# A change to a kernel

A Trainium2 kernel in Tile. Each change is traced through the code before it is run; then its result is given, and at the end why.

## The inputs

From the reference program:

~~~python
D_MODEL = 2048
BATCH = 1
SEQ = 512
DEPTH = 1
HG_HEADS = 8
HG_DK = 128
HG_DV = 128
HG_WIDTH = HG_HEADS * HG_DK
HG_CHUNK = 64
AT_HEADS = 16
AT_KV_HEADS = 4
AT_HEAD_DIM = 64
AT_GROUP = AT_HEADS // AT_KV_HEADS
AT_WIDTH = AT_HEADS * AT_HEAD_DIM
KV_WIDTH = AT_KV_HEADS * AT_HEAD_DIM
WINDOW = 128
BLOCK = 128
N_BUCKETS = 32
MAX_EXACT = N_BUCKETS // 2
MAX_DISTANCE = 128
D_FF = 4 * D_MODEL
N_BRANCH = 2
EPS = 1e-6
NEG_INF = -1e30
IN_WIDTH = 4 * HG_WIDTH + AT_WIDTH + 2 * KV_WIDTH + N_BRANCH * D_MODEL
IN_OFFSETS = (
    HG_WIDTH,
    2 * HG_WIDTH,
    3 * HG_WIDTH,
    4 * HG_WIDTH,
    4 * HG_WIDTH + AT_WIDTH,
    4 * HG_WIDTH + AT_WIDTH + KV_WIDTH,
    4 * HG_WIDTH + AT_WIDTH + 2 * KV_WIDTH,
    4 * HG_WIDTH + AT_WIDTH + 2 * KV_WIDTH + D_MODEL,
)
kernel_name = "hgrn2_swa_sink_gated_hybrid_block"
_first_inputs = setup_inputs
_narrow_inputs = setup_inputs
~~~

The reference program's inputs, by name, type and shape:

~~~text
x: float32 [1, 512, 2048]
c: float32 [1, 2048]
w_ada: float32 [1, 2048, 12288]
b_ada: float32 [1, 12288]
norm1_g: float32 [1, 2048]
norm2_g: float32 [1, 2048]
w_in: float32 [1, 2048, 9728]
hg_lb_logits: float32 [2, 1024]
hg_out_norm_g: float32 [1, 128]
q_norm_g: float32 [1, 64]
k_norm_g: float32 [1, 64]
attn_sinks: float32 [1, 16]
rel_bias_table: float32 [32, 16]
w_branch_hg: float32 [1, 1024, 2048]
w_branch_attn: float32 [1, 1024, 2048]
w_out: float32 [1, 2048, 2048]
w_ff1: float32 [1, 2048, 8192]
w_ff2: float32 [1, 8192, 2048]
~~~

## The kernel

This version passes the check below. Parts that the changes do not touch are left out, as marked.

~~~python
import math
from contextlib import ExitStack
import numpy as np
import concourse.bass as bass
import concourse.tile as tile
from concourse import mybir
from concourse._compat import with_exitstack
F32 = mybir.dt.float32
F32R = mybir.dt.float32r
AF = mybir.ActivationFunctionType
ALU = mybir.AluOpType
AX = mybir.AxisListType
PSUM = bass.MemoryType.PSUM
P = 128
T = 512
D = 2048
KT = 16
NH = 8
EPS = 1e-6
G0 = 12
HELD = (0, 2, 4, 8)
GF = 4
AHEAD = 2
PACE = 1.35
NACC = 3
NMX = 5
NADA = 12
FIRST = ("ident", "adaT")
FILL = 288
SKEW = (1, 3)
NDV = 4
SCH = ((0,), (1,), (2, 3), (4, 5), (), ())
BUFS = {"A": 32, "O": 25, "C": 16, "T": 6, "L": 5, "ada": 3, "raw": 3, "wt": 4, "B": 32, "S": 2}
WT = 7 * 2 * P
MLP = ("B", "S")
MID = ("O", "L")
class Plan:
    def __init__(self):
        self.clk = {"PE": 0.0, "DVE": 0.0, "ACT": 0.0}
        self.last = 0.0
        self.gens = []
        self.live = {}
    def op(self, eng, ns):
        now = self.clk["PE"]
        t = max(self.clk[eng], now if eng != "PE" else 0.0) + ns
        self.clk[eng] = t
        self.last = max(self.last, t + 200.0)
    def spawn(self, gen, rank=1):
        self.gens.append([rank, len(self.gens), 0.0, gen])
        self.gens.sort(key=lambda e: (e[0], e[1]))
    def drive(self, lag=2500.0):
        progress = True
        while progress:
            progress = False
            for e in list(self.gens):
                now = self.clk["PE"]
                if e[2] > now or max(self.clk["DVE"], self.clk["ACT"]) > now + (lag if e[0] < 9 else 1000.0):
                    continue
                self.last = now
# ... lines 60 to 62 left out
                except StopIteration:
                    self.gens.remove(e)
                    r = None
                progress = progress or r != "wait"
                if r != "wait":
                    break
    def until(self, cond):
        n = 0
        while not cond():
            self.drive()
            if not cond():
                self.clk["PE"] += 200.0
            n += 1
            assert n < 5000, "stuck"
@with_exitstack
def tile_block(ctx, tc, xT, cT, wada1, wada2, badaT, g1T, g2T, wg0, win, wbat, wbhg, wout, wfg, wfp, wst,
               wff2, lbT, hggT, qgT, kgT, sinks, table, ident_d, mask_d, onehot_d, neg_d, outT):
    nc = tc.nc
    pl = Plan()
    PE, G, SP = nc.tensor, nc.gpsimd, nc.sync
    fst = ctx.enter_context(tc.tile_pool(name="fst", bufs=1))
    act = ctx.enter_context(tc.tile_pool(name="act", bufs=1))
    cst = ctx.enter_context(tc.tile_pool(name="cst", bufs=1))
    tiny = ctx.enter_context(tc.tile_pool(name="tiny", bufs=1))
    psA = ctx.enter_context(tc.tile_pool(name="psA", bufs=NACC, space=PSUM))
    psM = ctx.enter_context(tc.tile_pool(name="psM", bufs=NMX, space=PSUM))
    dram = ctx.enter_context(tc.tile_pool(name="dram", bufs=1, space=bass.MemoryType.DRAM))
    cst.tile([P, FILL], F32, name="fill")
    late = ctx.enter_context(ExitStack())
    pools = {"mid": late.enter_context(tc.tile_pool(name="mid", bufs=1))}
    def home(tag):
        return pools["mlp"] if tag in MLP else pools["mid"] if tag in MID else act
    uid = [0]
    def nm(s):
        uid[0] += 1
        return f"{s}_{uid[0]}"
    def free_size(ap):
        n = 1
        for s in ap.shape[1:]:
            n *= s
        return n
    def tt(out, in0, in1, op):
        nc.vector.tensor_tensor(out=out, in0=in0, in1=in1, op=op)
        pl.op("DVE", free_size(out) * 1.04 + 70)
    def stt(out, in0, scalar, in1, op0, op1):
        nc.vector.scalar_tensor_tensor(out=out, in0=in0, scalar=scalar, in1=in1, op0=op0, op1=op1)
        pl.op("DVE", free_size(out) * 1.04 + 70)
    def ts(out, in0, s1, op0, s2=None, op1=None):
        if op1 is None:
            nc.vector.tensor_scalar(out=out, in0=in0, scalar1=s1, scalar2=None, op0=op0)
        else:
            nc.vector.tensor_scalar(out=out, in0=in0, scalar1=s1, scalar2=s2, op0=op0, op1=op1)
        pl.op("DVE", free_size(out) * 0.6 + 70)
    def vcopy(out, in_):
        nc.vector.tensor_copy(out=out, in_=in_)
        pl.op("DVE", free_size(out) * 1.04 + 70)
    tab = [None]
    SETS = {AF.Exp: 6, AF.Ln: 6, AF.Sigmoid: 2}
    def act_set(n):
        if tab[0] != n:
            if n == 6:
                nc.scalar.preload_act_table_set("natural_log_exp_and_others")
            tab[0] = n
            pl.op("ACT", 1283)
    def sact(out, in_, func, **kw):
        need = SETS.get(func)
        c = free_size(out) * 0.833 + 100 + (93 if "accum_out" in kw else 0)
        if need is not None:
            act_set(need)
        nc.scalar.activation(out=out, in_=in_, func=func, **kw)
        pl.op("ACT", c)
    def mm(out, lhsT, rhs, start=True, stop=True):
        PE.matmul(out, lhsT=lhsT, rhs=rhs, start=start, stop=stop)
        pl.op("PE", max(free_size(rhs) / 2.4, 25) * (1 if lhsT.dtype == F32R else 4))
    def tr(out, in_):
        PE.transpose(out=out, in_=in_, identity=ident)
        pl.op("PE", 107)
    def take(tag, shape=None, dt=F32, name=None):
        pl.live[tag] = pl.live.get(tag, 0) + 1
        return home(tag).tile(shape or [P, T], dt, tag=tag, bufs=BUFS[tag], name=nm(name or tag))
    def drop(tag, n=1):
        pl.live[tag] -= n
        assert pl.live[tag] >= 0, tag
    def room(tag, n=1):
        return pl.live.get(tag, 0) + n <= (NMX if tag == "mx" else BUFS[tag])
    def need(tag, n=1):
        while not room(tag, n):
            yield "wait"
    def mx():
        pl.live["mx"] = pl.live.get("mx", 0) + 1
        return psM.tile([P, T], F32, tag="mx", name=nm("mx"))
    def acc():
        return psA.tile([P, T], F32, tag="acc", name=nm("acc"))
    def small(n=4):
        return tiny.tile([P, n], F32, tag="s", bufs=8, name=nm("s"))
    def cload(name, shape, src, dt=F32):
        t = (fst if name in FIRST else cst).tile(shape, dt, name=name)
        G.dma_start(out=t, in_=src)
        return t
    c_sb = cload("c_sb", [P, KT], cT)
    x_t = []
    for kt in range(KT):
        t = take("C")
        SP.dma_start(out=t, in_=xT[:, kt, :])
        x_t.append(t)
    g1_sb = cload("g1_sb", [P, KT], g1T)
    adaT = cload("adaT", [P, 96], badaT)
# ... lines 170 to 181 left out
    mask = cst.tile([P, P], mybir.dt.uint8, name="mask")
    eps = cst.tile([P, 1], F32, name="eps")
    nc.vector.memset(eps, EPS)
    ones = cst.tile([P, P], F32, name="ones")
    nc.vector.memset(ones, 1.0)
    one = ones[:, 0:1]
    sel = cst.tile([P, 1], F32, name="sel")
# ... lines 189 to 191 left out
    bones = cst.tile([P, P], F32, name="bones")
# ... lines 193 to 195 left out
    adaq = cst.tile([P, 16, 4], F32, name="adaq")
    cdram = dram.tile([P, KT], F32, name="cdram")
    cd = cdram[:, :]
    G1 = cst.tile([P, KT], F32, name="G1")
    G2 = cst.tile([P, KT], F32, name="G2")
    c_act = cst.tile([P, KT], F32, name="c_act")
    lb = cst.tile([P, NH], F32, name="lb")
    oml = cst.tile([P, NH], F32, name="oml")
# ... lines 204 to 207 left out
    def split(src, hi, lo):
        sact(hi, src, AF.Copy)
        tt(lo, src, hi.bitcast(F32), ALU.subtract)
    def mm3(ps, whi, wlo, x, first, last):
        mm(ps, whi, x[0], first, False)
        mm(ps, whi, x[1], False, False)
        mm(ps, wlo, x[0], False, last)
    def newton(ps, s, y, w):
        stt(w, ps, EPS / s, w, ALU.add, ALU.mult)
        ts(w, w, -0.5 * s, ALU.mult, 1.5, ALU.add)
        tt(y, y, w, ALU.mult)
    def rstd_g(ps, s, y, w):
        sact(w, ps, AF.Ln, bias=eps, scale=s)
        sact(y, w, AF.Exp, scale=-0.5)
        sact(w, y, AF.Square)
        yield
        newton(ps, s, y, w)
    def run(gen):
        for _ in gen:
            pass
    items = []
    loads = []
    def add_load(src, n):
        loads.append((src, n))
        return len(loads) - 1
    def add_item(ld, c0, w, emit, pre=None, post=None, prep=None):
        items.append((ld, c0, w, emit, pre, post, prep or split_plain))
    def wt():
        return act.tile([P, WT], F32R, tag="wt", bufs=BUFS["wt"], name=nm("wt"))
    def split_plain(raw):
        t = wt()
        hi, lo = t[:, 0:T], t[:, T:2 * T]
        split(raw, hi, lo)
        return hi, lo
    def add_tile(srcs, xs, post, pre=None):
        cell = {}
        nk = 8 * len(srcs)
        for hf, src in enumerate(srcs):
            ld = add_load(src, 1024)
            for q in range(2):
                k0 = hf * 8 + q * 4
                def emit(hi, lo, k0=k0):
                    x = xs(k0 + 4)
                    if k0 == 0:
                        cell["ps"] = acc()
                    for k in range(4):
                        mm3(cell["ps"], hi[:, k * P:(k + 1) * P], lo[:, k * P:(k + 1) * P], x[k0 + k], k0 + k == 0,
                            k0 + k == nk - 1)
                        if k == 1:
                            pl.drive()
                end = k0 + 4 == nk
                add_item(ld, q * T, T, emit, pre if k0 == 0 else None, (lambda: post(cell["ps"])) if end else None)
    def ready(tiles):
        def get(k):
            pl.until(lambda: len(tiles) >= k)
            return tiles
        return get
    def halves(w, n):
        return [w[n, :, 0:1024], w[n, :, 1024:2048]]
    ahead_of = {}
# ... lines 268 to 272 left out
    def pump_loads():
        done = items[state["split"]][0] if state["split"] < len(items) else len(loads)
        while state["load"] < len(loads) and state["load"] < done + BUFS["raw"]:
            src, n = loads[state["load"]]
            if state["load"] in doubled and not room("S") and not room("T", 5):
                return
            raw = act.tile([P, n], F32, tag="raw", bufs=BUFS["raw"], name=nm("raw"))
            if state["load"] in doubled:
                n -= 2 * P
                raw = raw[:, 0:n]
                full, src = src, src[:, 0:n]
            SP.dma_start(out=raw, in_=src)
            if state["load"] in doubled:
                c = 2 * P
                tag = "S" if room("S") else "T"
                s = take(tag)
                SP.dma_start(out=s, in_=src[:, 0:2 * c])
                G.dma_start(out=s.rearrange("p (n c) -> p n c", c=c),
                            in_=full[:, None, 3 * c:4 * c].to_broadcast([P, 2, c]), accum_op=ALU.add)
                raw = (raw, s, tag)
            raws[state["load"]] = raw
            state["load"] += 1
    def pump_splits(upto):
        while state["split"] < min(upto + 1, len(items)):
            ld, c0, w, *_, prep = items[state["split"]]
            wts[state["split"]] = prep(raws[ld][:, c0:c0 + w]) if prep is split_plain else prep(*raws[ld])
            state["split"] += 1
    def step(ahead=AHEAD, drive=True):
        i = state["item"]
        state["item"] += 1
        pump_loads()
        pump_splits(i + ahead_of.get(i, ahead))
        pump_loads()
        _, _, _, emit, pre, post, _ = items[i]
        if pre:
            pre()
        emit(*wts.pop(i))
        if post:
            post()
        if todo:
            todo.pop(0)()
        if drive:
            pl.drive()
    def ada_step(a, raw, kt):
        if kt == 0:
            ts(a, raw, c_act[:, 0:1], ALU.mult)
        else:
            stt(a, raw, c_act[:, kt:kt + 1], a, ALU.mult, ALU.add)
    def ada_cols(a, ps, w):
        for j in range(4):
            mm(ps[:, j:j + 1], a[:, j * P:(j + 1) * P], w)
    def ada_acc():
        return pools["mid"].tile([P, T], F32, tag="aa", bufs=1, name=nm("aa"))
    def ada_rest():
        n = 0
        raw = []
        def fetch(n):
            while len(raw) < min(n + BUFS["ada"], 256):
                t = pools["mid"].tile([P, T], F32, tag="ada", bufs=BUFS["ada"], name=nm("ada"))
                SP.dma_start(out=t, in_=wada2[len(raw)])
                raw.append(t)
        fetch(0)
        for g in range(4):
# ... lines 336 to 353 left out
            for q in range(1, 4):
                tt(t, t, adaq[:, :, q], ALU.add)
            tt(adaT[:, d], t, adaT[:, d], ALU.add)
            yield
    h = []
    ev = {}
    def evac_to(key, tag, func):
        def post(ps):
            pl.until(lambda: room(tag))
            t = take(tag)
            sact(t, ps, func)
            ev[key] = t
        return post
    def evac_silu(key, tag):
        def post(ps):
            pl.until(lambda: room(tag))
            t = take(tag)
            sact(t, ps, AF.Sigmoid)
            tt(t, ps, t, ALU.mult)
            ev[key] = t
        return post
# ... lines 375 to 377 left out
    def start_evac(i, j, ps):
        last = j == KT // 2 - 1
        key = skeys[i]
        if i in HELD:
            if not last:
                return
            src = ps
        else:
            if j == 0:
                sums[i] = take("O")
                sact(sums[i], ps, AF.Copy)
            else:
                tt(sums[i], ps, sums[i], ALU.add)
            drop("mx")
            src = sums[i]
        if last:
            if i < len(akeys):
                if i in HELD:
                    evac_to(key, "O", AF.Copy)(src)
                else:
                    ev[key] = src
                return
            if key[0] in ("q", "g"):
                evac_silu(key, "C")(src)
            else:
                evac_to(key, "C", AF.Copy if key[0] == "v" else AF.Sigmoid)(src)
            if i in HELD[NACC:]:
                drop("mx")
            elif i not in HELD:
                drop("O")
    held = {}
    for j in range(KT // 2):
        for g in range(G0 // 2):
            if g % 2 == 0:
                ld = add_load(wg0[j, g // 2], 1024)
            def emit(hi, lo, j=j, g=g):
                for s in range(2):
                    i = 2 * g + s
                    if i not in HELD:
                        ps = mx()
                    elif j == 0:
                        ps = held[i] = acc() if i in HELD[:NACC] else mx()
                    else:
                        ps = held[i]
                    stop = i not in HELD or j == KT // 2 - 1
                    for k in range(2):
                        c = slice((2 * s + k) * P, (2 * s + k + 1) * P)
                        mm3(ps, hi[:, c], lo[:, c], h[2 * j + k], (i not in HELD or j == 0) and k == 0, stop and k == 1)
                    start_evac(i, j, ps)
            add_item(ld, (g % 2) * T, T, emit)
    n_start = len(items)
    widx = [0]
    def next_win():
        n = widx[0]
        widx[0] += 1
        return halves(win, n)
    hx = ready(h)
    for hd in range(NH):
        if hd == 2:
            for kk in akeys:
                add_tile(next_win(), hx, evac_to((1, kk), "O", AF.Copy))
        for kk in ("f", "q", "v", "g"):
            key = (kk, hd)
            if key in skeys:
                continue
            if kk == "f":
                add_tile(next_win(), hx, evac_to(key, "C", AF.Sigmoid))
            elif kk == "v":
                add_tile(next_win(), hx, evac_to(key, "C", AF.Copy))
            else:
                add_tile(next_win(), hx, evac_silu(key, "C"))
    n_mix = len(items)
    m = {}
    sig = {}
    xb = {0: [], 1: []}
    mg = []
    def gate_post(br, n):
        def post(ps):
            pl.until(lambda: room("T"))
            t = take("T")
            sact(t, ps, AF.Sigmoid)
            sig[br, n] = t
        return post
    def branch_post(br, n):
        def post(ps):
            s = sig.pop((br, n))
            if br == 0:
                pl.until(lambda: room("C"))
                m[n] = take("C")
                tt(m[n], ps, s, ALU.mult)
# ... lines 468 to 475 left out
    def split_raw(src, dst):
        for t in src:
            yield from need("O", 2)
            hi, lo = take("O", dt=F32R), take("O", dt=F32R)
            split(t, hi, lo)
            drop("O")
            dst.append((hi, lo))
            yield
    def split_hg():
        yield from split_raw(ohg, xb[1])
    def split_m():
        for n in range(KT):
            while n not in msdone:
                yield "wait"
            hi, lo = take("A", dt=F32R), take("A", dt=F32R)
            split(m[n], hi, lo)
            drop("C")
            mg.append((hi, lo))
            yield
    msdone = {}
    def gates_done(ps):
        gate_post(1, KT - 1)(ps)
        drop("A", 32)
        pl.spawn(split_m(), 0)
# ... lines 500 to 504 left out
                def post(ps, br=br, n=n - SKEW[br]):
                    branch_post(br, n)(ps)
                    if br == 1:
                        msdone[n] = True
# ... lines 509 to 512 left out
    def xload(n):
        def pre():
            xr[n] = take("T")
            SP.dma_start(out=xr[n], in_=xT[:, n, :])
        return pre
    def out_post(n):
        def post(ps):
# ... lines 520 to 531 left out
            if n == KT - 2:
                pl.until(lambda: not pl.gens)
                late.close()
                pools["mlp"] = late.enter_context(tc.tile_pool(name="mlp", bufs=1))
# ... lines 536 to 541 left out
    HALF = [slice(0, T // 2), slice(T // 2, T)]
# ... lines 543 to 545 left out
    def part(xs, c):
        return xs[0][:, c], xs[1][:, c]
    def out_part(q, c, ps):
        hi, lo = kept[q]
        for k in range(4):
            mm3(ps[:, c], hi[:, k * P:(k + 1) * P], lo[:, k * P:(k + 1) * P], part(mg[4 * q + k], c), q + k == 0,
                q + k == 6)
    def x1_half(c, ps):
        stt(x1[-1][:, c], ps[:, c], adaT[:, 47:48], sqs["x"][:, c], ALU.mult, ALU.add)
        sact(sqs["q"][:, c], x1[-1][:, c], AF.Square)
    def sum_half(c):
        mm(sqs["ps"][:, c], ones, sqs["a"][:, c], True, False)
        mm(sqs["ps"][:, c], ones, sqs["q"][:, c], False, True)
    def norm_half(c):
        run(rstd_g(sqs["ps"][:, c], 1.0 / D, sqs["r"][:, c], sqs["w"][:, c]))
    def make_h2(kt, c=slice(0, T)):
        scale_h2(kt, c)
        shift_h2(kt, c)
    def scale_h2(kt, c=slice(0, T)):
        if kt == len(h2):
            h2.append((take("A", dt=F32R), take("A", dt=F32R)))
        if kt not in bare:
            bare[kt] = take("B")
        t = bare[kt]
        stt(t[:, c], x1[kt][:, c], G2[:, kt:kt + 1], sqs["r"][:, c], ALU.mult, ALU.mult)
    def shift_h2(kt, c=slice(0, T)):
        hi, lo = part(h2[kt], c)
        t = bare[kt]
        b = adaT[:, 48 + kt:49 + kt]
        sact(hi, t[:, c], AF.Identity, bias=b)
        stt(lo, t[:, c], b, hi.bitcast(F32), ALU.add, ALU.subtract)
    def last_start():
        xload(KT - 1)()
        sqs["x"] = xr.pop(KT - 1)
        sqs["ps"] = mx()
        x1.append(take("C"))
        kept.clear()
    def last_emit(q):
        def emit(hi, lo):
            a, b = HALF
            i = state["item"]
            kept.append((hi, lo))
            pl.until(lambda: len(mg) >= 4 * q + 4)
            if q == 0:
                sqs["pa"], sqs["pb"] = acc(), acc()
            out_part(q, a, sqs["pa"])
            if q < 3:
                return
            sqs["q"] = take("T")
            x1_half(a, sqs["pa"])
            drop("A", 32)
            out_part(0, b, sqs["pb"])
            pump_splits(i)
            sum_half(a)
            sqs["r"], sqs["w"] = take("T"), take("T")
            norm_half(a)
            out_part(1, b, sqs["pb"])
            make_h2(0, a)
            pump_splits(i + 1)
            out_part(2, b, sqs["pb"])
            out_part(3, b, sqs["pb"])
            x1_half(b, sqs["pb"])
            drop("T")
            make_h2(1, a)
            kept.clear()
# ... lines 611 to 617 left out
    def first_part(kt, w, c):
        for i in range(GF):
            o = slice(i * P, (i + 1) * P)
            mm3(gf[i][:, c], w[0][:, o], w[1][:, o], part(h2[kt], c), kt == 0 and c.start == 0, kt == KT - 1)
    def first_emit(kt):
        def emit(hi, lo):
            a, b = HALF
            if kt == 0:
                gf.extend(mx() for _ in range(GF))
            if kt >= 4:
                if kt + 3 < KT:
                    scale_h2(kt + 3)
                if kt + 2 < KT:
                    shift_h2(kt + 2)
                first_part(kt, (hi, lo), slice(0, T))
                return
            kept.append((hi, lo))
            first_part(kt, kept[kt], a)
            if kt == 0:
                sum_half(b)
                drop("T", 2)
                make_h2(2, a)
                norm_half(b)
                drop("T")
                drop("mx")
            elif kt == 1:
                make_h2(3, a)
                make_h2(0, b)
                make_h2(1, b)
            elif kt == 2:
                make_h2(2, b)
                make_h2(3, b)
            else:
                for k in range(4):
                    first_part(k, kept[k], b)
                    if k < 2:
                        pump_splits(state["item"] + k)
                        scale_h2(4 + k)
                    if 0 < k < 3:
                        shift_h2(3 + k)
                    if k == 2:
                        scale_h2(6)
        return emit
    def first_post():
        drop("T")
        pl.spawn(first_evac(), 0)
    def first_evac():
        for p in gf:
            ff1_post(0)(p)
            drop("mx")
            yield
    for kt in range(KT):
        if kt % 2 == 0:
            ld = add_load(wfg[kt // 2], 1024)
        if kt in (2, 3):
            ahead_of[len(items)] = 3 - kt
        add_item(ld, (kt % 2) * T, T, first_emit(kt), None, first_post if kt == KT - 1 else None)
    NG = 64 // GF
    a_t = {g: [] for g in range(NG)}
    tb = {}
    sd = cst.tile([P, KT // 2], F32, name="sd")
    def shift_diff():
        sh = adaT[:, 48:64].rearrange("p (j c) -> p j c", c=2)
        tt(sd, sh[:, :, 0], sh[:, :, 1], ALU.subtract)
    def t_sums(j):
        a, b = HALF
        e, o = bare[2 * j], bare[2 * j + 1]
        sb = adaT[:, 49 + 2 * j:50 + 2 * j]
        x, y = take("T"), take("T")
        tt(x[:, a], e[:, b], e[:, a], ALU.subtract)
        stt(x[:, b], x[:, a], sb, o[:, b], ALU.subtract, ALU.subtract)
        stt(y[:, a], e[:, b], sd[:, j:j + 1], o[:, b], ALU.add, ALU.subtract)
        tt(y[:, b], o[:, b], o[:, a], ALU.subtract)
        tt(y[:, b], y[:, b], x[:, a], ALU.subtract)
        drop("B", 2)
        tb[j] = [x, y]
    def t_split(j):
        a, b = HALF
        x, y = tb[j]
        hi, lo = take("B", dt=F32R), take("B", dt=F32R)
        split(y, hi, lo)
        drop("T")
        z = take("B", [P, 2, T // 2], F32R)
        split(x[:, b], z[:, 0, :], z[:, 1, :])
        tb[j] = [x, (z[:, 0, :], z[:, 1, :]), (hi[:, a], lo[:, a]), (hi[:, b], lo[:, b])]
    def t_last(j):
        a, b = HALF
        hi, lo = part(h2[2 * j], b)
        split(tb[j][0][:, a], hi, lo)
        drop("T")
        tb[j][0] = (hi, lo)
    def hidden(r, g):
        hi, lo = take("B", dt=F32R), take("B", dt=F32R)
        split(r, hi, lo)
        drop("T")
        a_t[g].append((hi, lo))
    def relu2(ps):
        r = take("T")
        sact(r, ps, AF.Relu)
        sact(r, r, AF.Square)
        return r
    def ff1_post(g):
        def post(ps):
            hidden(relu2(ps), g)
        return post
    waiting = []
    def split_waiting(g):
        rs = list(waiting)
        waiting.clear()
        if rs:
            todo.append(lambda: [hidden(r, g) for r in rs])
    def ff2_post(g, n):
        def post(ps):
            stt(x1[n], ps, adaT[:, 80 + n:81 + n], x1[n], ALU.mult, ALU.add)
            if g == NG - 1:
                SP.dma_start(out=outT[n], in_=x1[n])
            if n == KT - 1:
                drop("B", 2 * GF)
                split_waiting(g + 1)
        return post
    B22, B11, B12, S1, S3, S2, S4 = range(0, WT, 2 * P)
    def split_seven(raw, s13, tag):
        hi, lo = wt(), wt()
# ... lines 741 to 753 left out
    def seven_pair(p, now):
        g = p // 2
        cell = {}
        def take_banks():
            if now:
                cell["b"] = [mx() for _ in range(4)]
            else:
                cell["b"] = [mx()] + [acc() for _ in range(3)]
        def unit(u):
            def emit(hi, lo):
                a, b = HALF
                if u == 0:
                    take_banks()
                b0, b1, b2, b3 = cell["b"]
                for kp in range(2):
                    j = 2 * u + kp
                    pl.until(lambda: len(tb.get(j, ())) == 4 and isinstance(tb[j][0], tuple))
                    e, o = h2[2 * j], h2[2 * j + 1]
                    t1, t2, t3, t4 = tb[j]
                    first, last = j == 0, j == KT // 2 - 1
                    for ps, c, w, x in ((b0, a, B11, part(e, a)), (b1, a, B12, part(o, a)), (b1, b, S2, t2),
                                        (b2, a, S3, t3), (b2, b, S1, t1), (b3, a, B22, t4), (b3, b, S4, part(o, b))):
                        w += kp * P
                        mm3(ps[:, c], hi[:, w:w + P], lo[:, w:w + P], x, first and c is a,
                            last and (c is b or ps is b0))
            return emit
        def sums1():
            b0, b1, _, _ = cell["b"]
            e1 = cell["e1"] = take("T", [P, 2, T // 2])
            e2 = cell["e2"] = take("T", [P, 2, T // 2])
            sact(e2[:, 0, :], b0[:, HALF[0]], AF.Copy)
            tt(e1, b1.rearrange("p (n c) -> p n c", n=2), e2[:, 0:1, :].to_broadcast([P, 2, T // 2]), ALU.add)
        def sums2():
            e1, e2, b2 = cell["e1"], cell["e2"], cell["b"][2].rearrange("p (n c) -> p n c", n=2)
            tt(e2, e1[:, 1:2, :].to_broadcast([P, 2, T // 2]), b2, ALU.subtract)
            tt(e1[:, 1, :], e2[:, 0, :], b2[:, 1, :], ALU.subtract)
        def sums3():
# ... lines 791 to 804 left out
            else:
                waiting.extend([r0, r1])
        def post():
            todo.extend([sums1, sums2, sums3])
# ... lines 809 to 813 left out
    def ff2_group(g):
        kept2 = {}
        def flush():
            while todo:
                todo.pop(0)()
        for n in range(KT):
# ... lines 820 to 822 left out
            def part2(n, ks):
                hi, lo, ps = kept2[n]
                for k in ks:
                    mm3(ps, hi[:, k * P:(k + 1) * P], lo[:, k * P:(k + 1) * P], a_t[g][k], k == 0, k == 3)
            def emit(hi, lo, n=n, early=early, part2=part2):
                kept2[n] = (hi, lo, mx() if n < 3 and not early or early and n == 3 else acc())
                if not early:
                    pl.until(lambda: len(a_t[g]) == GF)
                    part2(n, range(4))
                    return
                part2(n, range(2))
                if n == 0:
                    flush()
                if n == 3:
                    for m in range(4):
                        part2(m, range(2, 4))
            def post(n=n, early=early):
                for m in range(4) if early else (n,):
                    ff2_post(g, m)(kept2.pop(m)[2])
                    if m == 3 and early or m < 3 and not early:
                        drop("mx")
            if early:
                ahead_of[len(items)] = 3 - n
            elif n == KT - 1 and g < NG - 1:
                ahead_of[len(items)] = 1
            add_item(ld, (n % 2) * T, T, emit, None, post if not early or n == 3 else None)
    def tiles45(i):
        def post(ps):
            waiting.append(relu2(ps))
            if i == 1:
                rest = lambda: None
                todo.append(lambda: (t_last(0), t_last(1)))
                for j in range(2, KT // 2):
                    if j == 6:
                        todo.extend([rest] * (16 - len(todo)))
                    if j > 5:
                        todo.append(lambda j=j: (t_sums(j), t_split(j), t_last(j)))
                    else:
                        todo.extend([lambda j=j: (t_sums(j), t_split(j)), lambda j=j: t_last(j), rest])
        return post
    for i in range(2):
        add_tile(halves(wfp, i), ready(h2), tiles45(i), (lambda: todo.extend(
            [shift_diff, lambda: t_sums(0), lambda: t_split(0), lambda: t_sums(1), lambda: t_split(1)])) if i == 1 else None)
    ff2_group(0)
    for g in range(1, NG):
# ... lines 868 to 871 left out
    def make_lb():
        mxl = small(8)
        tt(mxl, lbl[:, 0, :], lbl[:, 1, :], ALU.max)
        d = tiny.tile([P, 2, NH], F32, tag="s16", bufs=1, name=nm("s16"))
        for r in range(2):
            tt(d[:, r, :], lbl[:, r, :], mxl, ALU.subtract)
        sact(d, d, AF.Exp)
        den = small(8)
        tt(den, d[:, 0, :], d[:, 1, :], ALU.add)
        nc.vector.reciprocal(out=den, in_=den)
        tt(lb, d[:, 0, :], den, ALU.mult)
        ts(oml, lb, -1.0, ALU.mult, 1.0, ALU.add)
        ts(qg_sb, qg_sb, 0.125, ALU.mult)
    rv = dram.tile([16, 383], F32, name="rv")
    rap = rv[:, :]
    def bias_rows():
        psb = mx()
        mm(psb[0:16, 0:383], tab_sb, oneh)
        tt(negc, psb[0:16, 0:383], negc, ALU.add)
        drop("mx")
        G.dma_start(out=rv, in_=negc)
        drop("T", 2)
    def startup():
        nf = [0]
        raw = {}
        def prefetch(n):
            while nf[0] < min(n, 8 * KT):
                j, kt = divmod(nf[0], KT)
                raw[j, kt] = take("O")
                SP.dma_start(out=raw[j, kt], in_=wada1[j, kt])
                nf[0] += 1
        prefetch(NADA)
        ps = mx()
        for kt in range(KT):
            sq = take("T")
            sact(sq, x_t[kt], AF.Square)
            if kt % 2 == 0:
                sq0 = sq
            else:
                tt(sq, sq0, sq, ALU.add)
                mm(ps, ones, sq, kt == 1, kt == KT - 1)
                drop("T", 2)
        c32 = take("L", [P, KT, 32])
        vcopy(c32, c_act[:, :, None].to_broadcast([P, KT, 32]))
        r1, w = take("T"), take("T")
        run(rstd_g(ps, 1.0 / D, r1, w))
        drop("T")
        drop("mx")
        for kt in range(2):
            tt(x_t[kt], x_t[kt], r1, ALU.mult)
        make_lb()
        cell = {}
        def ada_round(j, r):
            nd = NDV if j else 0
            if r == 0:
                cell["ps"] = mx()
                if nd:
                    cell["a"] = ada_acc()
            ps = cell["ps"]
            for g in range(4):
                kt = 4 * r + g
                if kt < nd:
                    ada_step(cell["a"], raw.pop((j, kt)), kt)
                else:
                    mm(ps[32 * g:32 * g + 32, :], c32[:, kt, :], raw.pop((j, kt)), 4 * r == nd, r == 3)
                drop("O")
            prefetch(KT * j + 4 * r + 4 + NADA)
            if r == 3:
                cell["s"] = take("L")
                if nd:
                    stt(cell["s"], ps, sel, cell["a"], ALU.mult, ALU.add)
                else:
                    sact(cell["s"], ps, AF.Copy)
                drop("mx")
        def ada_end(j):
            cell["ps"] = mx()
            ada_cols(cell["s"], cell["ps"], one if NDV and j else sel)
            drop("L")
        def make_h(j):
            c0 = 2 * j
            ps = cell["ps"]
            tt(adaT[:, 16 + c0:18 + c0], ps[:, 2:4], adaT[:, 16 + c0:18 + c0], ALU.add)
            tt(adaT[:, c0:c0 + 2], ps[:, 0:2], adaT[:, c0:c0 + 2], ALU.add)
            drop("mx")
            stt(G1[:, c0:c0 + 2], adaT[:, 16 + c0:18 + c0], 1.0, g1_sb[:, c0:c0 + 2], ALU.add, ALU.mult)
            for kt in (c0, c0 + 1):
                t, s, b = x_t[kt], G1[:, kt:kt + 1], adaT[:, kt:kt + 1]
                hi, lo = take("A", dt=F32R), take("A", dt=F32R)
                if j == 0:
                    sact(hi, t, AF.Identity, scale=s, bias=b)
                    ts(t, t, s, ALU.mult, b, ALU.add)
                    tt(lo, t, hi.bitcast(F32), ALU.subtract)
                else:
                    stt(t, t, s, r1, ALU.mult, ALU.mult)
                    sact(hi, t, AF.Identity, bias=b)
                    stt(lo, t, b, hi.bitcast(F32), ALU.add, ALU.subtract)
                drop("C")
                h.append((hi, lo))
        for r in range(4):
            ada_round(0, r)
            if r == 0:
                pump_loads()
            if r == 2:
                bias_rows()
        pump_splits(1)
        ada_end(0)
        make_h(0)
        for j in range(8):
            if j == 6:
                mask_load()
            for g in range(G0 // 2):
                step(2, drive=False)
                if j < 7:
                    for r in SCH[g]:
                        if r < 4:
                            ada_round(j + 1, r)
                        elif r == 4:
                            ada_end(j + 1)
                        else:
                            make_h(j + 1)
        drop("T")
        drop("L")
    oat = []
    def k_norm(raw):
        yield from need("L", 3)
        yield from need("mx")
# ... lines 998 to 1000 left out
        p2 = mx()
        mm(p2, bones, sq)
        yield
        yield from rstd_g(p2, 1.0 / 64, y, sq)
        drop("mx")
        stt(raw, raw, kg_sb, y, ALU.mult, ALU.mult)
        drop("L", 2)
    def q_rstd(tiles, out):
# ... lines 1009 to 1012 left out
        for t in tiles:
            sqs4.append(take("L"))
            sact(sqs4[-1], t, AF.Square)
            ts(t, t, qg_sb, ALU.mult)
        yield
        for j in range(4):
            mm(p2[32 * j:32 * j + 32, :], bones[:, ::4], sqs4[j])
        drop("L", 4)
        yield
        yield from need("L")
        sq = take("L")
        sact(sq, p2, AF.Copy)
        drop("mx")
        yield
# ... lines 1027 to 1032 left out
        v, y, w = (tiny.tile([P, 32], F32, tag="q32", bufs=3, name=nm("q32")) for _ in range(3))
        ts(v.rearrange("p (n j) -> p n j", j=8), p2.rearrange("p (n j) -> p n j", j=P)[:, :, ::16], 1.0 / 64, ALU.mult,
           EPS, ALU.add)
        drop("mx")
        yield
        sact(y, v, AF.Ln)
        sact(y, y, AF.Exp, scale=-0.5)
# ... lines 1040 to 1045 left out
    def att_unit(c, n, i, st):
        qn, kn, vn, rq, bias, o = st["q"], st["k"], st["vn"], st["rq"][0], st["bias"], st["o"]
# ... lines 1048 to 1074 left out
        for j in range(4):
            L = ls[j // 2][:, j % 2, 0:w]
# ... lines 1077 to 1080 left out
        for j in range(4):
            L = ls[j // 2][:, j % 2, 0:w]
# ... lines 1083 to 1120 left out
        bias = []
# ... lines 1122 to 1128 left out
        def v_nat():
            yield from need("mx")
            pst = mx()
            for n in range(4):
                tr(pst[:, n * P:(n + 1) * P], vT[:, n * P:(n + 1) * P])
            yield
            sact(vT.rearrange("p (n c) -> p n c", c=P), pst.rearrange("p (n c) -> p n c", c=P), AF.Copy)
            drop("mx")
        def part(g):
            yield from g
            fin.append(1)
# ... lines 1140 to 1149 left out
        def unit(n, i):
            yield from att_unit(c, n, i, st)
            st["done"] += 1
# ... lines 1153 to 1163 left out
    def mask_load():
        hgc["m"] = take("L", [P, P], mybir.dt.uint32)
        G.dma_start(out=hgc["m"], in_=mask_d)
    def hg_consts():
        vcopy(mask, hgc["m"])
        drop("L")
        hgc["rmask"] = take("C")
        nc.vector.memset(hgc["rmask"], 1.0)
        nc.vector.memset(hgc["rmask"].rearrange("p (n c) -> p n c", c=64)[:, :, 0:1], 0.0)
        hgc["smz"] = take("C", [P, 4, P])
        nc.vector.memset(hgc["smz"], 0.0)
        hgc["kez"] = take("C", [P, 8, 64])
        nc.vector.memset(hgc["kez"], 0.0)
        hgc["kfree"] = hgc["sfree"] = 0
    def chunks(t):
        return t.rearrange("p (n c) -> p n c", c=64)
    def hgrn(hd):
        def wait(k):
            while (k, hd) not in ev:
                yield "wait"
# ... lines 1184 to 1194 left out
        sact(f2, f2, AF.Ln, scale=2.0 ** 64)
# ... lines 1196 to 1209 left out
        sact(bm, bm, AF.Exp, scale=-1.0)
        sact(bl, bl, AF.Exp, scale=-1.0)
# ... lines 1212 to 1306 left out
        sact(y, y, AF.Exp, scale=-0.5)
# ... lines 1308 to 1322 left out
        t = take("O")
        stt(t, po, hgg_sb, ev["g", hd], ALU.mult, ALU.mult)
        drop("mx")
        drop("C")
        ohg.append(t)
        if hd == NH - 1:
            drop("C", 3)
    ctx.enter_context(tc.manual_schedule())
    startup()
    assert state["item"] == n_start
# ... lines 1333 to 1338 left out
    pl.spawn(ada_rest(), 9)
    while state["item"] < len(items):
        if state["item"] == n_mix:
            pl.until(lambda: len(oat) == 8)
        step()
_HQ, _HF, _HI, _HG, _AQ, _AK, _AV, _GH, _GA = 0, 1024, 2048, 3072, 4096, 5120, 5376, 5632, 7680
def _aq_cols(c, j):
    a, b = _AQ + (8 * c + j) * 64, _AQ + (8 * c + 4 + j) * 64
    return list(range(a, a + 64)) + list(range(b, b + 64))
def _bucket(dist):
    n = np.maximum(dist, 0)
    nf = np.maximum(n, 1).astype(np.float32)
    large = 16 + (np.log(nf / np.float32(16)) / np.float32(math.log(8.0)) * np.float32(16)).astype(np.int32)
    return np.where(n < 16, n, np.minimum(large, 31))
def kernel(**inputs):
    import concourse.bacc as _bacc
    import concourse.tile as _tile
    from concourse.bass_utils import run_bass_kernel_spmd as _run
    I = {k: np.asarray(v) for k, v in inputs.items()}
    cc = np.ascontiguousarray
    def kxn(w):
        k, n = w.shape
        return cc(w.reshape(k // P, P, n // P, P).transpose(2, 1, 0, 3).reshape(n // P, P, k))
    def chans(v):
        return cc(v.reshape(-1, P).T)
    w_ada = I["w_ada"][0]
    a1 = cc(w_ada[:, 0:4096].reshape(KT, P, 2, 8, 256).transpose(3, 0, 1, 2, 4).reshape(8, KT, P, 512))
    a2 = cc(w_ada[:, 4096:].reshape(KT, 4, 32, 4, 16, P).transpose(3, 1, 4, 5, 2, 0).reshape(256, P, T))
    w_in = I["w_in"][0]
    r = lambda a, n=P: list(range(a, a + n))
    att = [[r(_AK + 128 * c), r(_AV + 128 * c)] + [_aq_cols(c, j) for j in range(4)] for c in range(2)]
    tiles = list(att[0])
    for hd in range(NH):
        if hd == 2:
            tiles += att[1]
        tiles += [r(o + 128 * hd) for o in (_HF, _HQ, _HI, _HG)]
    tiles += [r(_GA + 128 * n) for n in range(KT)] + [r(_GH + 128 * n) for n in range(KT)]
    wg0 = cc(w_in[:, sum(tiles[:G0], [])].reshape(8, 2, P, G0 // 4, 4, P).transpose(0, 3, 2, 4, 1, 5)
             .reshape(8, G0 // 4, P, 1024))
    win = kxn(w_in[:, sum(tiles[G0:], [])])
    rows = []
    for c in range(2):
        for j in range(4):
            rows += [q - _AQ for q in _aq_cols(c, j)]
    wbat = kxn(I["w_branch_attn"][0][rows])
    wbhg = kxn(I["w_branch_hg"][0])
    wout = kxn(I["w_out"][0])
    w1 = I["w_ff1"][0]
    wfp = kxn(w1[:, GF * P:6 * P])
    blk = w1.reshape(4, 2, 2, P, 32, 2, P)[:, :, :, :, 3:]
    wst = cc(np.stack([blk[:, :, c, :, :, r] for r, c in ((1, 1), (0, 0), (0, 1), (1, 0))])
             .transpose(4, 1, 3, 0, 2, 5).reshape(29, 4, P, 1024))
    wfg = cc(w1[:, :GF * P].reshape(8, 2, P, GF * P).transpose(0, 2, 1, 3).reshape(8, P, 2 * GF * P))
    wff2 = cc(I["w_ff2"][0].reshape(16, 4, P, 8, 2, P).transpose(0, 3, 2, 4, 1, 5).reshape(16, 8, P, 1024))
    u = np.arange(383)
    dist = u - 127
    valid = (dist >= 0) & (dist < 128)
    onehot = (np.arange(32)[:, None] == _bucket(np.where(valid, dist, 0))[None, :]).astype(np.float32)
    neg = np.where(valid, np.float32(0), np.float32(-1e30))[None, :].repeat(16, 0).astype(np.float32)
    s_i, c_i = np.arange(P)[:, None], np.arange(P)[None, :]
    mask = ((s_i // 64 == c_i // 64) & (s_i <= c_i)).astype(np.uint32)
    arrays = {
        "xT": cc(I["x"][0].T.reshape(KT, P, T).transpose(1, 0, 2)),
        "cT": chans(I["c"][0]),
        "wada1": a1, "wada2": a2,
        "badaT": chans(I["b_ada"][0]),
        "g1T": chans(I["norm1_g"][0]), "g2T": chans(I["norm2_g"][0]),
        "wg0": wg0, "win": win, "wbat": wbat, "wbhg": wbhg, "wout": wout, "wfg": wfg, "wfp": wfp, "wst": wst, "wff2": wff2,
        "lbT": cc(I["hg_lb_logits"].reshape(2, NH, P).transpose(2, 0, 1)),
        "hggT": cc(I["hg_out_norm_g"].reshape(P, 1)),
        "qgT": cc(np.tile(I["q_norm_g"][0], 2).reshape(P, 1)),
        "kgT": cc(np.tile(I["k_norm_g"][0], 2).reshape(P, 1)),
        "sinks": cc(I["attn_sinks"]),
        "table": cc(I["rel_bias_table"]),
        "ident": np.eye(P, dtype=np.float32),
        "mask": mask, "onehot": onehot, "neg": neg,
    }
    nc = _bacc.Bacc("TRN2", target_bir_lowering=False, num_devices=1, dynamic_dma_scratch_size=1024)
    args = [nc.dram_tensor(n, a.shape, mybir.dt.from_np(a.dtype), kind="ExternalInput").ap() for n, a in arrays.items()]
    args.append(nc.dram_tensor("outT", (KT, P, T), F32, kind="ExternalOutput").ap())
    with _tile.TileContext(nc) as tc:
        tile_block(tc, *args)
    r = _run(nc, [arrays], core_ids=[0])
    y = r.results[0]["outT"]
    return cc(np.asarray(y).reshape(D, T).T.reshape(1, T, D))
~~~

## The check

Each version is built for the chip and then run in the instruction-level simulator with its race detector on. The run must end, and the outputs must be finite and agree with the reference within bounds. A version can fail by a data race, a semaphore race, a deadlock, NaN or inf, wrong values, a read of memory that it has not written, or a refusal by the build. The simulator fills memory that was never written with NaN and refuses most reads of bytes that still belong to an earlier tile. Tile gives a tile its slot at its first write; tiles of one tag take their slots in the order in which the code first writes them, while other ready work may be reordered; a deadlock over slots is found when the kernel is built.

## Change 1, to the kernel above

~~~diff
--- before.py
+++ after.py
@@ -29,6 +29,7 @@
 FILL = 288
 SKEW = (1, 3)
 NDV = 4
+SCH0 = ((), (), (0, 1), (2, 3), (4, 5), ())
 SCH = ((0,), (1,), (2, 3), (4, 5), (), ())
 BUFS = {"A": 32, "O": 25, "C": 16, "T": 6, "L": 5, "ada": 3, "raw": 3, "wt": 4, "B": 32, "S": 2}
 WT = 7 * 2 * P
@@ -75,7 +76,7 @@
             n += 1
             assert n < 5000, "stuck"
 @with_exitstack
-def tile_block(ctx, tc, xT, cT, wada1, wada2, badaT, g1T, g2T, wg0, win, wbat, wbhg, wout, wfg, wfp, wst,
+def tile_block(ctx, tc, xT, cT, wada0, wada1, wada2, badaT, g1T, g2T, wg0, win, wbat, wbhg, wout, wfg, wfp, wst,
                wff2, lbT, hggT, qgT, kgT, sinks, table, ident_d, mask_d, onehot_d, neg_d, outT):
     nc = tc.nc
     pl = Plan()
@@ -406,24 +407,41 @@
             elif i not in HELD:
                 drop("O")
     held = {}
+    second = []
+    begun = []
     for j in range(KT // 2):
         for g in range(G0 // 2):
             if g % 2 == 0:
                 ld = add_load(wg0[j, g // 2], 1024)
-            def emit(hi, lo, j=j, g=g):
-                for s in range(2):
-                    i = 2 * g + s
-                    if i not in HELD:
-                        ps = mx()
-                    elif j == 0:
-                        ps = held[i] = acc() if i in HELD[:NACC] else mx()
-                    else:
-                        ps = held[i]
-                    stop = i not in HELD or j == KT // 2 - 1
+            def bank(i, j):
+                if i not in HELD:
+                    return mx()
+                if j == 0:
+                    held[i] = acc() if i in HELD[:NACC] else mx()
+                return held[i]
+            def one_product(ps, w, i, j, k):
+                c = slice((2 * (i % 2) + k) * P, (2 * (i % 2) + k + 1) * P)
+                mm3(ps, w[0][:, c], w[1][:, c], h[2 * j + k], (i not in HELD or j == 0) and k == 0,
+                    (i not in HELD or j == KT // 2 - 1) and k == 1)
+            def emit(hi, lo, j=j, g=g, bank=bank, one_product=one_product):
+                if j == 0 and g < 3:
+                    for i in (2 * g, 2 * g + 1):
+                        begun.append((i, bank(i, j), (hi, lo)))
+                        one_product(*begun[-1][1:], i, j, 0)
+                    if g < 2:
+                        return
+                    second.pop()()
+                    for i, ps, w in begun:
+                        one_product(ps, w, i, j, 1)
+                        start_evac(i, j, ps)
+                    return
+                for i in (2 * g, 2 * g + 1):
+                    ps = bank(i, j)
                     for k in range(2):
-                        c = slice((2 * s + k) * P, (2 * s + k + 1) * P)
-                        mm3(ps, hi[:, c], lo[:, c], h[2 * j + k], (i not in HELD or j == 0) and k == 0, stop and k == 1)
+                        one_product(ps, (hi, lo), i, j, k)
                     start_evac(i, j, ps)
+            if j == 0 and g in (1, 2):
+                ahead_of[len(items)] = 3 - g
             add_item(ld, (g % 2) * T, T, emit)
     n_start = len(items)
     widx = [0]
@@ -892,7 +910,7 @@
         G.dma_start(out=rv, in_=negc)
         drop("T", 2)
     def startup():
-        nf = [0]
+        nf = [KT]
         raw = {}
         def prefetch(n):
             while nf[0] < min(n, 8 * KT):
@@ -900,7 +918,14 @@
                 raw[j, kt] = take("O")
                 SP.dma_start(out=raw[j, kt], in_=wada1[j, kt])
                 nf[0] += 1
-        prefetch(NADA)
+        def fetch0(n):
+            while nf0[0] < min(n, KT):
+                i = nf0[0]
+                raw0.append(take("O"))
+                SP.dma_start(out=raw0[i], in_=wada0[i])
+                nf0[0] += 1
+        nf0, raw0 = [0], []
+        fetch0(NADA)
         ps = mx()
         for kt in range(KT):
             sq = take("T")
@@ -922,11 +947,10 @@
         make_lb()
         cell = {}
         def ada_round(j, r):
-            nd = NDV if j else 0
+            nd = NDV
             if r == 0:
                 cell["ps"] = mx()
-                if nd:
-                    cell["a"] = ada_acc()
+                cell["a"] = ada_acc()
             ps = cell["ps"]
             for g in range(4):
                 kt = 4 * r + g
@@ -938,14 +962,11 @@
             prefetch(KT * j + 4 * r + 4 + NADA)
             if r == 3:
                 cell["s"] = take("L")
-                if nd:
-                    stt(cell["s"], ps, sel, cell["a"], ALU.mult, ALU.add)
-                else:
-                    sact(cell["s"], ps, AF.Copy)
+                stt(cell["s"], ps, sel, cell["a"], ALU.mult, ALU.add)
                 drop("mx")
         def ada_end(j):
             cell["ps"] = mx()
-            ada_cols(cell["s"], cell["ps"], one if NDV and j else sel)
+            ada_cols(cell["s"], cell["ps"], one)
             drop("L")
         def make_h(j):
             c0 = 2 * j
@@ -957,32 +978,55 @@
             for kt in (c0, c0 + 1):
                 t, s, b = x_t[kt], G1[:, kt:kt + 1], adaT[:, kt:kt + 1]
                 hi, lo = take("A", dt=F32R), take("A", dt=F32R)
-                if j == 0:
-                    sact(hi, t, AF.Identity, scale=s, bias=b)
-                    ts(t, t, s, ALU.mult, b, ALU.add)
-                    tt(lo, t, hi.bitcast(F32), ALU.subtract)
-                else:
-                    stt(t, t, s, r1, ALU.mult, ALU.mult)
-                    sact(hi, t, AF.Identity, bias=b)
-                    stt(lo, t, b, hi.bitcast(F32), ALU.add, ALU.subtract)
+                stt(t, t, s, r1, ALU.mult, ALU.mult)
+                sact(hi, t, AF.Identity, bias=b)
+                stt(lo, t, b, hi.bitcast(F32), ALU.add, ALU.subtract)
                 drop("C")
                 h.append((hi, lo))
-        for r in range(4):
-            ada_round(0, r)
-            if r == 0:
-                pump_loads()
-            if r == 2:
-                bias_rows()
-        pump_splits(1)
-        ada_end(0)
-        make_h(0)
+        def first_chunk(s):
+            ps = mx()
+            for i in range(KT // 2):
+                for u in range(2):
+                    kt, t = 2 * i + u, raw0[KT // 2 * s + i]
+                    mm(ps[32 * (kt % 4):32 * (kt % 4) + 32, 0:256], c32[:, kt, :], t[:, 256 * u:256 * u + 256], kt < 4,
+                       kt > KT - 5)
+                drop("O")
+                fetch0(KT // 2 * s + i + 1 + NADA)
+                if nf0[0] == KT:
+                    prefetch(KT + max(0, KT // 2 * s + i + 1 + NADA - KT))
+                if s == 0 and i == 1:
+                    pump_loads()
+                if s == 0 and i == 6:
+                    pump_splits(2)
+                if s == 1 and i == 3:
+                    bias_rows()
+            t = take("L")
+            sact(t[:, 0:256], ps[:, 0:256], AF.Copy)
+            drop("mx")
+            cs = mx()
+            for j in range(2):
+                mm(cs[:, j:j + 1], t[:, j * P:(j + 1) * P], sel)
+            drop("L")
+            tt(adaT[:, 16 + s:17 + s], cs[:, 1:2], adaT[:, 16 + s:17 + s], ALU.add)
+            tt(adaT[:, s:s + 1], cs[:, 0:1], adaT[:, s:s + 1], ALU.add)
+            drop("mx")
+            stt(G1[:, s:s + 1], adaT[:, 16 + s:17 + s], 1.0, g1_sb[:, s:s + 1], ALU.add, ALU.mult)
+            x, g, b = x_t[s], G1[:, s:s + 1], adaT[:, s:s + 1]
+            hi, lo = take("A", dt=F32R), take("A", dt=F32R)
+            sact(hi, x, AF.Identity, scale=g, bias=b)
+            ts(x, x, g, ALU.mult, b, ALU.add)
+            tt(lo, x, hi.bitcast(F32), ALU.subtract)
+            drop("C")
+            h.append((hi, lo))
+        first_chunk(0)
+        second.append(lambda: first_chunk(1))
         for j in range(8):
             if j == 6:
                 mask_load()
             for g in range(G0 // 2):
                 step(2, drive=False)
                 if j < 7:
-                    for r in SCH[g]:
+                    for r in (SCH if j else SCH0)[g]:
                         if r < 4:
                             ada_round(j + 1, r)
                         elif r == 4:
@@ -1363,6 +1407,7 @@
         return cc(v.reshape(-1, P).T)
     w_ada = I["w_ada"][0]
     a1 = cc(w_ada[:, 0:4096].reshape(KT, P, 2, 8, 256).transpose(3, 0, 1, 2, 4).reshape(8, KT, P, 512))
+    a0 = cc(w_ada[:, 0:4096].reshape(8, 2, P, 2, KT, P)[:, :, :, :, :2].transpose(4, 0, 2, 1, 3, 5).reshape(KT, P, 512))
     a2 = cc(w_ada[:, 4096:].reshape(KT, 4, 32, 4, 16, P).transpose(3, 1, 4, 5, 2, 0).reshape(256, P, T))
     w_in = I["w_in"][0]
     r = lambda a, n=P: list(range(a, a + n))
@@ -1400,7 +1445,7 @@
     arrays = {
         "xT": cc(I["x"][0].T.reshape(KT, P, T).transpose(1, 0, 2)),
         "cT": chans(I["c"][0]),
-        "wada1": a1, "wada2": a2,
+        "wada0": a0, "wada1": a1, "wada2": a2,
         "badaT": chans(I["b_ada"][0]),
         "g1T": chans(I["norm1_g"][0]), "g2T": chans(I["norm2_g"][0]),
         "wg0": wg0, "win": win, "wbat": wbat, "wbhg": wbhg, "wout": wout, "wfg": wfg, "wfp": wfp, "wst": wst, "wff2": wff2,
~~~

### Trace

1. Hunks in order.
- `SCH0` is added: which rounds follow each g when j is 0.
- `wada0` becomes a parameter.
- The start items: `bank` and `one_product` are factored out, and the first three items run k=0 early and k=1 later through `begun` and `second`. `ahead_of` is set for items 1 and 2. Tags touched: `mx`, `acc`, `wt`.
- `nf = [KT]`; `fetch0` fills `raw0` with tag "O".
- `ada_round` and `ada_end` lose their j=0 arms.
- `make_h` loses its j=0 arm, and `first_chunk(s)` replaces round 0 (tags "O", "L", "A", `mx`).
- On the host, `a0` is built and added to the dict.

2. Does `wada0` bind to the right array? The signature reads `xT, cT, wada0, wada1, wada2`, and the dict reads xT, cT, "wada0", "wada1", "wada2" in the same order. Arguments are positional, so they match.

3. Layout of `a0`. `reshape(8, 2, P, 2, KT, P)` splits 2048 rows into (i, u, p) and 4096 columns into (half, column block, c). `[..., :2]` on dim 4 keeps column blocks 0 and 1. `transpose(4, 0, 2, 1, 3, 5)` gives (s, i, p, u, half, c), which is 16 x 128 x 512. Tile 8s+i then holds, at `256 * u`, row block 2i+u with shift in the first 128 and scale in the next. The reader uses `raw0[KT // 2 * s + i]`, `t[:, 256 * u:256 * u + 256]` and `c32[:, kt, :]` with kt = 2i+u. The old `a1` order also had shift first (`ps[:, 0:2]` to `adaT[:, c0:...]`), and now `cs[:, 0:1]` goes to column s and `cs[:, 1:2]` to 16+s. The values agree.

4. PSUM flags in `first_chunk`. kt runs 0..15 and the output quadrant is kt % 4. start is `kt < 4`, so each quadrant gets exactly one start: kt=0 on partitions 0-31, kt=3 on 96-127. stop is kt 12..15. The Trainium skill's PSUM page states that clearing acts per bank and quadrant, so the start of kt=1 does not disturb quadrant 0. Only columns 0:256 are written, and only `ps[:, 0:256]` is read. `t[:, 0:256]` is likewise the only part read, by two matmuls with `sel`. In `cs`, the second start clears bits but not column 0's data, and column 0 is already complete.

5. Is `sel` right where the old code used it? Its fill lines are left out, but the old j=0 arm did `sact(cell["s"], ps, AF.Copy)` followed by `ada_cols(..., sel)`: the same reduction over the same row replicas. For j >= 1 the `one` arm is unchanged.

6. h values. `x_t[0]` and `x_t[1]` were multiplied by r1 in `for kt in range(2)`, before `first_chunk(0)`. `hi = x*g+b`, then `ts` recomputes it in fp32 and `lo` is the difference, as in the removed arm. `make_h` for j >= 1 still applies r1 itself. `h.append` order: h[0] in chunk 0, h[1] in chunk 1, then `make_h(1)` after g=4.

7. Does item 0 read h[1] before it exists? For j=0, g=0: i=0 and 1, `one_product(..., 0)` reads h[0] only. g=1: i=2, 3, the same. g=2: i=4, 5 with k=0, then `second.pop()()` appends h[1], then the loop over six entries does k=1. For g=3, h has 2 entries, and h[0], h[1] are enough. `begun[-1][1:]` unpacks to (ps, w), so the argument count is five. Flags: k=0 starts. k=1 stops for i=1, 3, 5, and does not for held 0, 2, 4, which continue at j=1 with start False. Each i has its own bank, so interleaving clears nothing.

8. PSUM slots. acc: i=0, 2, 4 take the three. mx: i=1, 3, 5 hold three. In chunk 1 `ps` is the fourth. `bias_rows` at i == 3 takes `psb`, the fifth of NMX = 5, and is evacuated by `tt(negc, ...)`. `cs` comes after `drop("mx")` of `ps`, with the `psb` slot also releasable. Peak is 5, and neither release depends on a later instruction. After g=2 the three are copied by `sact(sums[i], ps, ...)`. Rounds 0 and 1 of j=1 then use one; g=3 adds transient 6 and 7; g=4 holds 8, then 9, then `ada_end`. All within 5.

9. `wt` slots, four of them. Splits 0, 1, 2 come from `pump_splits(2)`. Step 0 has upto 2, nothing. Step 1 has `ahead_of` 2, upto 3: the fourth tile. Step 2 has `ahead_of` 1, upto 3, nothing. Without that limit a fifth tile would have waited for weights whose last read sits in the same emission; `ahead_of[len(items)] = 3 - g` closes it. Step 3 reaches 5, using the slots of items 0 and 1, whose last reads are already on the PE queue.

10. `raw` slots, three. `pump_loads` at i == 1 issues loads 0, 1, 2. Items 0..2 need loads 0 and 1. In step 0, split=3 gives done=1, so load 3 goes to load 0's slot, whose two splits are issued. In step 1, load 4 takes load 1's slot after split 3. The SP queue may block there, but the splits it waits for need no later SP transfer.

11. "O" slots, 25. `fetch0(12)` gives 12 live. i=0..3 of chunk 0 raise it to 16 issued; from there `prefetch(KT + max(0, ...))` issues raw[1, 0] at i=4 and reaches nf = 28 at the end of chunk 1. Live count stays 12. `ada_round(1, 0)` pops (1,0)..(1,3) and calls prefetch(32). Middle trip j=4, r=2: prefetch(64+8+4+12 = 88), while round 3 reads index 79 at most. At the end `8 * KT` caps it. Eight `sums` tiles bring the peak to about 20, as the old count had it.

12. `ada_round` with nd=4: round 0 is all DVE, and round 1 has `4 * r == nd` as start. SCH0[2] is (0, 1), so `ps` is first written in round 1 with no other mx taken between.

13. "T" and "L" bookkeeping. `bias_rows` drops two "T" taken in partly left out setup; r1 still counts as one, and no "T" is taken in steps 0..2. In `first_chunk`, "L" holds c32 plus one `t` at a time. `rv` is still written in startup, before attention is spawned. SBUF tags and sizes do not grow.

14. Operand legality: each DVE op with `cs` has one PSUM input, matmul outputs start at 0/32/64/96, and `x_t`, `c32` and `raw0` all have printed writers.

15. Weighing: no fault was found. The riskiest new access is `cs`/`psb` under full mx occupancy together with the held weights; it is closed by `drop("mx")` after the Copy and by `ahead_of[len(items)] = 3 - g`. The forecast is that the version passes.

Verdict before the run: it passes the check (chance of passing: 91 in 100).

### Result

The version passed the check.

## Why change 1 passed

A near version deadlocked:

~~~text
DeadlockException: Deadlock detected!
Tile mx_101_407 (needed by I-408, InstMatmult from kernel.py::135) is waiting for a slot of tag 'mx' of pool 'psM' (bufs=5); all of that tag's slots are held by mx_100_398, mx_75_331, mx_76_335, mx_93_374, mx_99_394.
If the tiles on a line above must be live at the same time, raise bufs= for their tag or give some of them another tag.
  line 1463, in kernel: with _tile.TileContext(nc) as tc:
~~~

From that version to this one:

~~~diff
--- before.py
+++ after.py
@@ -30,4 +30,5 @@
 SKEW = (1, 3)
 NDV = 4
+SCH0 = ((), (), (0, 1), (2, 3), (4, 5), ())
 SCH = ((0,), (1,), (2, 3), (4, 5), (), ())
 BUFS = {"A": 32, "O": 25, "C": 16, "T": 6, "L": 5, "ada": 3, "raw": 3, "wt": 4, "B": 32, "S": 2}
@@ -1026,5 +1027,5 @@
                 step(2, drive=False)
                 if j < 7:
-                    for r in SCH[g]:
+                    for r in (SCH if j else SCH0)[g]:
                         if r < 4:
                             ada_round(j + 1, r)
~~~

The risky place is item g=2 at j=0, with `mx` limited to `NMX = 5`. Before `second.pop()()` runs, outputs 1, 3 and 5 hold three banks with only k=0 done, because k=1 needs h[1]. `first_chunk(1)` takes a fourth for `ps`, and `bias_rows()` at `i == 3` takes a fifth for `psb`. That fits exactly only if no ada bank is open.

`SCH0 = ((), (), (0, 1), (2, 3), (4, 5), ())` keeps it so: `ada_round(1, 0)` runs only after item 2 has evacuated all three outputs.

The near version used `SCH[g]`, which calls round 0 after item 0. Round 0 is all vector work, yet its `cell["ps"] = mx()` precedes output 3's bank, and round 1 writes it after item 1. Until round 3 ends it stays held. Read in naming order, the message fits: mx_75 is output 1, mx_76 the ada bank, mx_93 output 3, mx_99 output 5, mx_100 the chunk's `ps`, and mx_101 very likely `psb`. None can be released: the outputs await h[1], the ada bank awaits later rounds, and `ps` awaits its remaining matmuls, issued behind `psb`'s on the tensor queue. The deciding rule, that a sixth live tile of a five-slot tag must wait, comes from the message. The values on a chip were not run.

The trace in hindsight. The forecast was right. Step 8 decided it: its count of three outputs, `ps` and `psb` recounts to five, and it places rounds 0 and 1 after the g=2 copies. Step 12 cites `SCH0[2]`.

Step 15 is false where it says the occupancy "is closed by `drop("mx")`": `drop` only lowers `pl.live`, and `mx()` never tests it. Its `ahead_of` line guards `wt` slots. What keeps the banks at five is the empty `SCH0` entries for g=0 and g=1.

Step 5 rested on left-out `sel` lines and step 13 on left-out setup. The pass settles both doubts for the simulator.

To carry over. When a change holds accumulation banks open across several items, count every tile of the tag live at the tightest call, including banks that interleaved rounds have already written and still hold, and find the schedule entry that keeps those rounds out.
